# Rework of the hand-over from the memory-attention output projection into the first feed-forward group: right-operand sums moved to GpSimd, ScalarE copies and squares reordered, TensorE waits relaxed

A Trainium2 kernel in raw Bass, reviewed for correctness before it was run.

## The reference

~~~python
import jax, jax.numpy as jnp
from jax import lax
import numpy as np
D_MODEL = 1024
BATCH = 1
SEQ = 1024
DEPTH = 1
HEAD_DIM = 64
N_HEADS_DIL = 8
N_HEADS_SB = 8
DIL_WIDTH = N_HEADS_DIL * HEAD_DIM
SB_WIDTH = N_HEADS_SB * HEAD_DIM
DIL_PATTERNS = ((128, 1), (512, 4), (2048, 16))
BLOCK = 128
ROPE_THETA = 500000.0
ROPE_DIM = HEAD_DIM // 4
N_MEM = 256
N_HEADS_MEM = 4
MEM_HEAD_DIM = 128
MEM_WIDTH = N_HEADS_MEM * MEM_HEAD_DIM
D_FF = -(-(8 * D_MODEL) // (3 * 256)) * 256
IN_COLS = 3 * DIL_WIDTH + 3 * SB_WIDTH + 2 * D_MODEL
RMS_EPS = 1e-6
MAX_POS_OFFSET = 1024
kernel_name = "hybrid_dilated_stickbreak_gated_block"
def _rmsnorm(x, g):
    xf = x.astype(jnp.float32)
    y = xf * lax.rsqrt(jnp.mean(xf * xf, axis=-1, keepdims=True) + RMS_EPS)
    return (y * g.astype(jnp.float32)).astype(x.dtype)
def _partial_rope(x, positions):
    half = ROPE_DIM // 2
    inv_freq = ROPE_THETA ** (-jnp.arange(half, dtype=jnp.float32) / half)
    ang = positions.astype(jnp.float32)[:, None, :, None] * inv_freq
    cos, sin = jnp.cos(ang), jnp.sin(ang)
    xf = x.astype(jnp.float32)
    x1, x2 = xf[..., :half], xf[..., half:ROPE_DIM]
    out = jnp.concatenate([x1 * cos - x2 * sin, x2 * cos + x1 * sin, xf[..., ROPE_DIM:]], axis=-1)
    return out.astype(x.dtype)
def _dilated_pattern(q, k, v, window, dilation):
    B, H, S, hd = q.shape
    L = S // dilation
    n_back = window // dilation
    C = BLOCK
    nb = -(-L // C)
    Lp = nb * C
    def to_stream(t):
        t = t.reshape(B, H, L, dilation, hd).transpose(0, 1, 3, 2, 4)
        t = jnp.pad(t, ((0, 0), (0, 0), (0, 0), (0, Lp - L), (0, 0)))
        return t.reshape(B, H, dilation, nb, C, hd)
    def with_prev(t):
        prev = jnp.pad(t, ((0, 0), (0, 0), (0, 0), (1, 0), (0, 0), (0, 0)))[:, :, :, :-1]
        return jnp.concatenate([prev, t], axis=4)
    qs = to_stream(q)
    kb = with_prev(to_stream(k))
    vb = with_prev(to_stream(v)).astype(jnp.float32)
    s = jnp.einsum('bhrnqd,bhrnkd->bhrnqk', qs, kb,
                   preferred_element_type=jnp.float32) * (hd ** -0.5)
    i = jnp.arange(C)[:, None]
    j = jnp.arange(2 * C)[None, :]
    dist = C + i - j
    band = (dist >= 0) & (dist <= n_back)
    in_cur = j >= C
    blk = jnp.arange(nb)[:, None, None]
    valid = band[None] & ((blk > 0) | in_cur[None])
    s = jnp.where(valid, s, -jnp.inf)
    m = jnp.max(s, axis=-1, keepdims=True)
    p = jnp.exp(s - m)
    den = jnp.sum(p, axis=-1)
    o = jnp.einsum('bhrnqk,bhrnkd->bhrnqd', p, vb) / den[..., None]
    lse = m[..., 0] + jnp.log(den)
    def from_stream(t):
        rest = t.shape[5:]
        t = t.reshape((B, H, dilation, Lp) + rest)[:, :, :, :L]
        t = jnp.moveaxis(t, 2, 3)
        return t.reshape((B, H, S) + rest)
    return from_stream(o), from_stream(lse)
def _dilated_attention(q, k, v):
    outs, lses = [], []
    for window, dilation in DIL_PATTERNS:
        o, lse = _dilated_pattern(q, k, v, window, dilation)
        outs.append(o)
        lses.append(lse)
    alpha = jax.nn.softmax(jnp.stack(lses, axis=0), axis=0)
    return jnp.einsum('gbhs,gbhsd->bhsd', alpha, jnp.stack(outs, axis=0))
def _stick_breaking(q, k, v):
    B, H, S, hd = q.shape
    nb = S // BLOCK
    qb = q.reshape(B, H, nb, BLOCK, hd).transpose(2, 0, 1, 3, 4)
    vf = v.astype(jnp.float32)
    kpos = jnp.arange(S)
    def block(args):
        qi, bi = args
        z = jnp.einsum('bhqd,bhkd->bhqk', qi, k,
                       preferred_element_type=jnp.float32) * (hd ** -0.5)
        qpos = bi * BLOCK + jnp.arange(BLOCK)
        strict = kpos[None, :] < qpos[:, None]
        log1m = jnp.where(strict, jax.nn.log_sigmoid(-z), 0.0)
        between = lax.cumsum(log1m, axis=3, reverse=True) - log1m
        a = jnp.where(strict, jnp.exp(jax.nn.log_sigmoid(z) + between), 0.0)
        return jnp.einsum('bhqk,bhkd->bhqd', a, vf)
    o = lax.map(block, (qb, jnp.arange(nb)))
    return o.transpose(1, 2, 0, 3, 4).reshape(B, H, S, hd)
def _memory_attention(hn, mem_n, w_q, w_kv, w_o):
    B, S, _ = hn.shape
    q = (hn @ w_q).reshape(B, S, N_HEADS_MEM, MEM_HEAD_DIM)
    kv = mem_n @ w_kv
    k = kv[..., :MEM_WIDTH].reshape(B, N_MEM, N_HEADS_MEM, MEM_HEAD_DIM)
    v = kv[..., MEM_WIDTH:].reshape(B, N_MEM, N_HEADS_MEM, MEM_HEAD_DIM)
    s = jnp.einsum('bshd,bmhd->bhsm', q, k,
                   preferred_element_type=jnp.float32) * (MEM_HEAD_DIM ** -0.5)
    p = jax.nn.softmax(s, axis=-1)
    o = jnp.einsum('bhsm,bmhd->bshd', p, v.astype(jnp.float32))
    return o.reshape(B, S, MEM_WIDTH).astype(hn.dtype) @ w_o
def _swiglu(n, w_gate, w_up, w_down):
    return (jax.nn.silu(n @ w_gate) * (n @ w_up)) @ w_down
def setup_inputs(seed: int = 0) -> dict:
    key = jax.random.key(seed)
    ks = jax.random.split(key, 20)
    def w(k, shape):
        return jax.random.normal(k, shape, jnp.float32) * (shape[-2] ** -0.5)
    def gain(k, shape):
        return 1.0 + 0.01 * jax.random.normal(k, shape, jnp.float32)
    x = jax.random.normal(ks[0], (BATCH, SEQ, D_MODEL), jnp.float32)
    mem = jax.random.normal(ks[1], (BATCH, N_MEM, D_MODEL), jnp.float32)
    offs = jax.random.randint(ks[2], (BATCH, 1), 0, MAX_POS_OFFSET, dtype=jnp.int32)
    positions = offs + jnp.arange(SEQ, dtype=jnp.int32)[None, :]
    return {
        "x": x,
        "mem": mem,
        "positions": positions,
        "g_mix": gain(ks[3], (DEPTH, D_MODEL)),
        "w_in": w(ks[4], (DEPTH, D_MODEL, IN_COLS)),
        "w_up_a": w(ks[5], (DEPTH, DIL_WIDTH, D_MODEL)),
        "w_up_b": w(ks[6], (DEPTH, SB_WIDTH, D_MODEL)),
        "w_out": w(ks[7], (DEPTH, D_MODEL, D_MODEL)),
        "g_mem_q": gain(ks[8], (DEPTH, D_MODEL)),
        "g_mem_kv": gain(ks[9], (DEPTH, D_MODEL)),
        "w_q_mem": w(ks[10], (DEPTH, D_MODEL, MEM_WIDTH)),
        "w_kv_mem": w(ks[11], (DEPTH, D_MODEL, 2 * MEM_WIDTH)),
        "w_o_mem": w(ks[12], (DEPTH, MEM_WIDTH, D_MODEL)),
        "g_ffn": gain(ks[13], (DEPTH, D_MODEL)),
        "w_ffn_gate": w(ks[14], (DEPTH, D_MODEL, D_FF)),
        "w_ffn_up": w(ks[15], (DEPTH, D_MODEL, D_FF)),
        "w_ffn_down": w(ks[16], (DEPTH, D_FF, D_MODEL)),
        "g_final": gain(ks[17], (D_MODEL,)),
    }
def reference(x, mem, positions, g_mix, w_in, w_up_a, w_up_b, w_out, g_mem_q, g_mem_kv,
              w_q_mem, w_kv_mem, w_o_mem, g_ffn, w_ffn_gate, w_ffn_up, w_ffn_down, g_final):
    B, S, _ = x.shape
    split_at = list(np.cumsum([DIL_WIDTH, DIL_WIDTH, DIL_WIDTH,
                               SB_WIDTH, SB_WIDTH, SB_WIDTH, D_MODEL]))
    def heads(t, nh):
        return t.reshape(B, S, nh, HEAD_DIM).transpose(0, 2, 1, 3)
    def merge(t):
        return t.transpose(0, 2, 1, 3).reshape(B, S, -1).astype(x.dtype)
    h = x
    for l in range(DEPTH):
        n = _rmsnorm(h, g_mix[l])
        proj = n @ w_in[l]
        qa, ka, va, qb, kb, vb, gate_a, gate_b = jnp.split(proj, split_at, axis=-1)
        qa = _partial_rope(heads(qa, N_HEADS_DIL), positions)
        ka = _partial_rope(heads(ka, N_HEADS_DIL), positions)
        o_a = merge(_dilated_attention(qa, ka, heads(va, N_HEADS_DIL)))
        o_b = merge(_stick_breaking(heads(qb, N_HEADS_SB), heads(kb, N_HEADS_SB),
                                    heads(vb, N_HEADS_SB)))
        mixed = (jax.nn.sigmoid(gate_a) * (o_a @ w_up_a[l])
                 + jax.nn.sigmoid(gate_b) * (o_b @ w_up_b[l]))
        h = h + mixed @ w_out[l]
        h = h + _memory_attention(_rmsnorm(h, g_mem_q[l]), _rmsnorm(mem, g_mem_kv[l]),
                                  w_q_mem[l], w_kv_mem[l], w_o_mem[l])
        h = h + _swiglu(_rmsnorm(h, g_ffn[l]), w_ffn_gate[l], w_ffn_up[l], w_ffn_down[l])
    return _rmsnorm(h, g_final)
_drawn_inputs = setup_inputs
def setup_inputs(seed=0):
    import zlib
    import numpy as np
    out = dict(_drawn_inputs(seed))
    spreads = {}
    factors = {'g_mix': 8.0, 'g_mem_q': 8.0, 'g_mem_kv': 8.0, 'g_ffn': 7.79, 'g_final': 5.751}
    for name, (base, spread) in spreads.items():
        noise = np.random.default_rng([zlib.crc32(name.encode()), seed]).standard_normal(out[name].shape)
        drawn = base * np.exp(spread * noise) if base else spread * noise
        out[name] = __import__('jax').numpy.asarray(drawn.astype(out[name].dtype))
    for name, factor in factors.items():
        out[name] = (out[name] * factor).astype(out[name].dtype)
    return out
~~~

## The kernel before

This version passed the check below.

Parts that the change does not touch are left out, as marked.

~~~python
from contextlib import ExitStack
import concourse.bass as bass
from concourse import mybir
ALU = mybir.AluOpType
ACT = mybir.ActivationFunctionType
F32 = mybir.dt.float32
F32R = mybir.dt.float32r
I32 = mybir.dt.int32
AX_X = mybir.AxisListType.X
P = 128
T = 1024
D = 1024
KT = D // P
HALF = 512
NB = T // P
HD = 64
PAIRS = 4
NM = 256
MH = 4
FF = 2816
FPAIRS = FF // P // 2
EPS = 1e-6
EARLY_H = 5
TINY = -1.0e30
NEG_MAX = -3.0e38
TILES_IN = 10
CHUNK = 3
CHUNKS_DOWN = 3
DOWN_GROUPS = CHUNKS_DOWN * KT // 2
CW = CHUNK * P
SEVEN_PAIRS = CHUNK * CHUNKS_DOWN
N_TILES = PAIRS * TILES_IN + KT + KT + MH + 2 * MH + KT // 2 + 4 * FPAIRS + 2 * DOWN_GROUPS + 4
G_MIX, G_MEMQ, G_MEMKV, G_FFN, G_FINAL = (KT * n for n in range(5))
LEFT = {"A11": 0, "S1": 1, "S2": 2, "S4": 3, "S3": 4, "A12": 5, "A22": 6}
SPLIT_AS = tuple(LEFT)
QUARTERS = ("A11", "A21", "A22", "A12")
RIGHT = ("B11", "T1", "T2", "B22", "T3", "B21", "T4")
SLOT = (0, 1, 2, 3, 0, 1, 2)
MADE = {"T3": 1, "T1": 2, "T2": 3, "T4": 4}
GROUPS = 2 * FPAIRS
SNAP_BANK = (6, 7, 4, 5)
PLACES = 34
LOADS = 12
CELLS = 4 + 7 * SEVEN_PAIRS + 4
HI_CELLS = {1: {"C": (25, 26, 27), "D": (28, 29, 30)}, 2: {"C": (31, 32, 33), "D": (34, 35, 36)},
# ... lines 46 to 49 left out
LO_CELLS = {0: {"A": (16, 17, 18), "C": (19, 20, 21), "D": (22, 23, 24)},
# ... lines 51 to 55 left out
LO_PLAIN = ((4, 5), (6, 7), (8, 9), (), (), (10, 11), (12, 13), (14, 15))
# ... lines 57 to 67 left out
CHUNKS = chunks_of("A", range(NB)) + chunks_of("B", reversed(range(NB)))
N_CHUNKS = len(CHUNKS)
N_A = N_CHUNKS // 2
LAG = 3
SLOTS = N_CHUNKS + LAG + 1
QUERIES = 2 * NB
# ... lines 74 to 125 left out
ROUND = Plan(("KB", "QB", "QA", "KA", "VB", "VA", "G0", "G1", "G2", "G3"),
             [3] * 6 + [2] * 6 + [3, 2, 3, 2, 3, 2, 2, 3, 2] + [1] * 6 + [2], {"TB": (12, 14), "TA": (18, 20)})
LIFT = 4
LAST = Plan(("KB", "QB", "VB", "G0", "G1", "G2", "G3", *[f"U{n}" for n in range(LIFT)]),
            [2] * 21 + [4, 4, 3, 3, 4, 3, 3], {"TB": (10, 12)})
PASSES_END = LAST.end[("G3", 1)]
LOAD_A = {2: (0,), 13: (1, 2), 17: (3,)}
HI_A = {5: 0, 16: 1, 17: 2, 19: 3}
LOAD_B = {PASSES_END + 2 + n: KT // 2 + n for n in range(3)}
RAW = {"QA": 0, "KA": 1, "VA": 2, "KB": 0, "QB": 1, "VB": 2, "G0": 0, "G1": 1, "G2": 0, "G3": 1}
SPLIT_NUMBER = {"KB": 3, "QB": 4, "QA": 5, "KA": 6, "TB": 3, "TA": 5}
HEAD_TILES = 3
HEAD_UNITS = 2 * HEAD_TILES
HEAD = ("K0", "QA", "KA", "VA", "K1", "K2", "K3", "V0", "V1", "V2", "V3")
HEAD_BANK = {"QA": 0, "KA": 2, "VA": 4}
KV_BANK = (6, 7, 6, 1, 2, 3, 6, 7)
def blk(n, size=P):
    return slice(n * size, (n + 1) * size)
def build(nc, xT, memT, positions, gains, weights, ident_d, rope_d, bias_d, mask_d, outT):
    with ExitStack() as ctx:
        gates_d = nc.dram_tensor("gates_scratch", [2 * KT, P, T], F32, kind="Internal").ap()
        kv_d = nc.dram_tensor("memory_kv_scratch", [4, P, T], F32, kind="Internal").ap()
        o_d = nc.dram_tensor("o_scratch", [KT, P, T], F32, kind="Internal").ap()
        a_d = nc.dram_tensor("hidden_scratch", [FPAIRS, 7, P, HALF], F32, kind="Internal").ap()
        def sem(name):
            return ctx.enter_context(nc.semaphore(name))
        def keep(name, shape, dt):
            return ctx.enter_context(nc.sbuf_tensor(name, shape, dt))
# ... lines 154 to 156 left out
        with ExitStack() as p:
            ua_hi, ua_lo = (p.enter_context(nc.sbuf_tensor(n, [P, KT, T], F32)) for n in ("ua_hi", "ua_lo"))
# ... lines 159 to 167 left out
        def phase(*tensors):
            with ExitStack() as p:
                return [p.enter_context(nc.sbuf_tensor(n, s, d)) for n, s, d in tensors]
# ... lines 171 to 241 left out
        ps = ctx.enter_context(nc.psum_tensor("ps", [P, 8, HALF], F32))
# ... lines 243 to 290 left out
        B_MIX = 0
        B_ROUND = B_MIX + HEAD_UNITS
        BANKS_ROUND = 2 * len(ROUND.names)
        B_GATED = B_ROUND + (PAIRS - 1) * BANKS_ROUND + 2 * len(LAST.names)
        B_PASSES = B_GATED - 2 * LIFT
        B_UP_B = B_GATED + 2 * LIFT
        B_OUT = B_UP_B + 2 * KT
        B_QM = B_OUT + 2 * KT
        B_OM = B_QM + 2 * MH
        B_FF = B_OM + 2 * KT
        B_END = B_FF + 2 * KT
        W_MIX = 2 * MH
        W_GATED = W_MIX + PAIRS * TILES_IN
        W_OUT = W_GATED + KT
        W_QM = W_OUT + KT
        W_OM = W_QM + MH
        W_FF = W_OM + KT // 2
        W_DOWN = W_FF + 7 * GROUPS
        W_RING = W_DOWN + 2
        W_END = W_RING + 7 * DOWN_GROUPS
        T_DOWN = W_FF + 2 * GROUPS
        T_PLAIN = T_DOWN + 2 * DOWN_GROUPS
        assert W_FF % 2 == 0 and T_PLAIN + 4 == N_TILES
        NORM_AT = KT + 1
        SUMMED = KT - 2
        POOL_NORMS = ((0, range(3, SUMMED)), (1, range(3, SUMMED)))
        DVE_NORMS = ((0, 1, 2, 6, 7), (0, 1, 2, 6, 7))
        def apart(eng):
            eng.nop(nofuse=True)
        HU = NB // 2
        MU = MH * HU
        Q_PASSES = {HU * (t - 2) + 2 + slot: [(t, n // 3, n % 3) for n in ns]
# ... lines 323 to 325 left out
        OM_PARTS = {11: (0, range(1)), 12: (0, range(1, 2)), 13: (1, range(1)), 14: (1, range(1, 2)),
# ... lines 327 to 329 left out
        def _(sp):
# ... lines 331 to 381 left out
            for g in range(GROUPS):
# ... lines 383 to 394 left out
                if g:
                    sp.wait_ge(w_split, split_before + 6)
                    sp.wait_ge(t_made, 4 * g)
                    sp.dma_start(stage[:, 0, HALF:], weights[tile][:, HALF:]).then_inc(b21_in, 16)
            sp.wait_ge(a_out, 112 * SEVEN_PAIRS + 80)
            load_cells(range(8), True)
            sp.wait_ge(t_made, 4 * GROUPS)
            sp.wait_ge(w_split, W_DOWN - 1)
            load_plain(0)
            load_cells(range(8, 12), True)
            sp.wait_ge(w_split, W_DOWN)
            load_plain(1)
            load_cells(range(12, 28), True)
            store_hidden(FPAIRS - 1)
            late = {4: (range(38, 41), range(41, 59)), 8: (range(59, 62), range(62, 71))}
            for d in range(DOWN_GROUPS):
                g, tile = GROUPS + d, T_DOWN + 2 * d
                split_before = W_RING + 7 * (d - 1)
                sp.wait_ge(w_split, split_before + 4 if d else W_DOWN + 1)
                sp.dma_start(stage[:, 0, 0:CW], weights[tile][:, 0:CW]).then_inc(b11_in, 16)
                if d == 0:
                    sp.dma_start(stage[:, 0, HALF:HALF + CW], weights[tile][:, HALF:HALF + CW]).then_inc(b21_in, 16)
                    sp.wait_ge(w_split, W_DOWN + 2)
                sp.dma_start(stage[:, 1, :], weights[tile + 1]).then_inc(f2_in, 16)
                if d in late:
                    load_cells(late[d][0])
                if d:
                    sp.wait_ge(w_split, split_before + 6)
                    sp.wait_ge(t_made, 4 * g)
                    sp.dma_start(stage[:, 0, HALF:HALF + CW], weights[tile][:, HALF:HALF + CW]).then_inc(b21_in, 16)
                if d == 0:
                    sp.wait_ge(c_read, 3 * GROUPS)
                    sp.wait_ge(a_out, 112 * SEVEN_PAIRS + 144)
                    load_cells(range(28, 34))
                if d == 1:
                    load_cells(range(34, 38))
                if d in late:
                    load_cells(late[d][1])
            sp.wait_ge(w_split, W_END - 1)
            sp.wait_ge(t_made, 4 * (GROUPS + DOWN_GROUPS))
            load_plain(2)
            sp.wait_ge(w_split, W_END)
            load_plain(3)
            for n, k in enumerate(DVE_NORMS[0]):
# ... lines 439 to 441 left out
            for half, ks in POOL_NORMS:
                for k in ks:
                    made += 1
                    sp.wait_ge(out_ready_p, made)
                    sp.dma_start(outT[k][:, blk(half, HALF)], h[:, k, blk(half, HALF)]).then_inc(out_done, 16)
        @block.gpsimd
        def _(pool):
            def split(b, loaded, tile_free, number):
                pool.wait_ge(w_in_s[b], loaded)
                if tile_free is not None:
                    pool.wait_ge(w_begun, tile_free)
                apart(pool)
                for part in range(2):
                    at = blk(part, HALF)
                    ins = pool.tensor_scalar(w_hi[:, b, at], stage[:, b, at], 1.0, 1.0, ALU.mult, ALU.mult)
                ins.then_inc(w_rounded, 1)
                pool.wait_ge(w_rounded, number)
                for part in range(4):
                    at = blk(part, 2 * P)
                    ins = pool.tensor_tensor(w_lo[:, b, at], stage[:, b, at], w_hi[:, b, at].bitcast(F32), ALU.subtract)
                ins.then_inc(w_split, 1)
            for t in range(len(HEAD)):
                pool.wait_ge(w_rounded, t + 1)
                for part in range(4):
                    at = blk(part, 2 * P)
                    ins = pool.tensor_tensor(w_lo[:, t % 2, at], stage[:, t % 2, at], w_hi[:, t % 2, at].bitcast(F32), ALU.subtract)
                ins.then_inc(w_split, 1)
            t = len(HEAD)
            split(t % 2, 16 * (t // 2 + 1), t, t + 1)
            with pool.Fori((t + 1) // 2, W_FF // 2 - 1) as i:
                for b in range(2):
                    split(b, i * 16 + 16, i * 2 + b, i * 2 + (b + 1))
            def add_square(q):
                part = rms[:, blk(q % 4 in (1, 2), HALF)]
                pool.wait_ge(squared, 2 * KT + q + 1)
                pool.wait_ge(summed, 2 * KT + q + 1)
                pool.tensor_tensor(part, part, sq[:, blk(q % 2, HALF)], ALU.add).then_inc(summed, 1)
            for b in range(2):
                pool.wait_ge(w_rounded, W_FF - 1 + b)
                for part in range(4):
                    at = blk(part, 2 * P)
                    ins = pool.tensor_tensor(w_lo[:, b, at], stage[:, b, at], w_hi[:, b, at].bitcast(F32), ALU.subtract)
                ins.then_inc(w_split, 1)
                for q in (range(3), range(3, 8))[b]:
                    add_square(q)
            with pool.Fori(0, GROUPS) as g:
                for pos, name in enumerate(RIGHT):
                    b, c = ring(pos)
                    pool.wait_ge(w_rounded, g * 7 + (W_FF + pos + 1))
                    for part in range(2):
                        at = slice(c + part * 2 * P, c + (part + 1) * 2 * P)
                        ins = pool.tensor_tensor(w_lo[:, b, at], right(name)[:, blk(part, 2 * P)],
                                                 w_hi[:, b, at].bitcast(F32), ALU.subtract)
                    ins.then_inc(w_split, 1)
            def first_split(nth, number):
                for part in range(4):
                    if part == 0:
                        pool.wait_ge(d_rounded, nth)
                    if part == 2:
                        pool.wait_ge(w_rounded, number)
                    at = blk(part, 2 * P)
                    ins = pool.tensor_tensor(w_lo[:, 0, at], stage[:, 0, at], w_hi[:, 0, at].bitcast(F32), ALU.subtract)
                ins.then_inc(w_split, 1)
            first_split(1, W_DOWN + 1)
            split(1, W_FF // 2 * 16 + 16, W_DOWN + 1, W_DOWN + 2)
            for e in range(7 * DOWN_GROUPS):
                b, c = e % 4 // 2, e % 2 * HALF
                pool.wait_ge(w_rounded, W_RING + e + 1)
                for part in range(2):
                    at = slice(c + part * CW // 2, c + (part + 1) * CW // 2)
                    ins = pool.tensor_tensor(w_lo[:, b, at], right(RIGHT[e % 7])[:, blk(part, CW // 2)],
                                             w_hi[:, b, at].bitcast(F32), ALU.subtract)
                ins.then_inc(w_split, 1)
            first_split(2, W_END + 1)
            split(1, W_FF // 2 * 16 + 32, W_END + 1, W_END + 2)
            for half in range(2):
                part = rms[:, blk(half, HALF)]
                for n in range(SUMMED):
                    pool.wait_ge(tail_squared, KT * half + n + 1)
                    if half or n:
                        pool.wait_ge(tail_summed, SUMMED * half + n)
                    pool.tensor_tensor(part, part, sq[:, blk(n % 2, HALF)], ALU.add).then_inc(tail_summed, 1)
            gained_so_far = 0
            for half, ks in POOL_NORMS:
                pool.wait_ge(rms_ready, 5 + 2 * half)
                for k in ks:
                    hk = h[:, k, blk(half, HALF)]
                    gained_so_far += 1
                    pool.wait_ge(gained, gained_so_far)
                    pool.tensor_tensor(hk, hk, rms[:, blk(half, HALF)], ALU.mult).then_inc(out_ready_p, 1)
        @block.tensor
        def _(pe):
            def passes(bank, units, mv_hi, mv_lo, which, ks, first, last, wait=None):
                n = 0
                total = len(which) * len(ks)
                for p in which:
                    w = w_lo if p == 2 else w_hi
                    mv = mv_lo if p == 1 else mv_hi
                    for k in ks:
                        if wait and p != 2 and k in (ks[0], ks[-1]):
                            made, count = wait[p]
                            pe.wait_ge(made, count + (k == ks[-1]))
                        b, c = units(k)
                        ins = pe.matmul(bank, w[:, b, c:c + P], mv(k), start=(first and n == 0),
# ... lines 546 to 550 left out
            def begin_tile(number):
                pe.wait_ge(w_split, number)
            def product(bank, b, half, which=(0, 1, 2), hi=None, lo=None, wait=None):
                hi, lo = hi or n_hi, lo or n_lo
# ... lines 555 to 562 left out
            def unit_pass(tile_number, buffer, half, p, banks_read):
                if p == 0:
                    if half == 0:
                        pe.wait_ge(w_rounded, tile_number)
                    pe.wait_ge(bank_free, banks_read)
                if p == 2 and half == 0:
# ... lines 569 to 891 left out
            for n in range(KT // 2):
                if n:
                    pe.wait_ge(w_rounded, W_OM + n + 1)
                for c in range(4):
                    if n:
# ... lines 897 to 906 left out
            def seven(g, up, first=False):
                y, z, x = (3, 4, 5) if up else (0, 1, 2)
                for pos, (bank, opening, closing) in enumerate((
                        (y, True, False), (z, True, False), (y, False, False), (z, False, True),
                        (y, False, False), (x, True, True), (y, False, True))):
                    name = ("A11", "S1", "S2", "S4", "S3", "A12", "A22")[pos]
                    b, c = ring(pos)
                    pe.wait_ge(w_rounded, g * 7 + (W_FF + pos + 1))
                    if pos == 0 and not first:
                        pe.wait_ge(c_read, g * 3 - 3)
                    if pos in (2, 3, 4, 6):
                        pe.wait_ge(snapped, g * 4 + {2: 1, 3: 2, 4: 3, 6: 4}[pos])
                    for p, w in enumerate((w_hi, w_hi, w_lo)):
                        if p == 2:
                            pe.wait_ge(w_split, g * 7 + (W_FF + pos + 1))
                        for k in range(4):
                            if first and not up and k in (0, 3) and p < 2:
                                made = 7 * k + SPLIT_AS.index(name) + 1 if k else 21
                                pe.wait_ge((nhi_ready, nlo_ready)[p], 2 * KT + made)
                            ins = pe.matmul(ps[:, bank, :], w[:, b, c + k * P:c + (k + 1) * P], left(name, k)[p == 1],
                                            start=(opening and p == 0 and k == 0), stop=(closing and p == 2 and k == 3), skip_group_check=True)
                            if p == 0 and k == 0:
                                ins.then_inc(w_begun, 1)
                    ins.then_inc(prod, 1)
                    if first and not up and pos == 4:
                        mean(4 * KT + 1)
            seven(0, False, True)
            seven(1, True, True)
            with pe.Fori(1, FPAIRS) as i:
                seven(i * 2, False)
                seven(i * 2 + 1, True)
            def halves(first, half):
                return lambda k: cell(first + 2 * k + half)[0], lambda k: cell(first + 2 * k + half)[1]
            pe.wait_ge(a_lo_s, 4)
            for n in range(KT):
                b = n // 4
                if n % 4 == 0:
                    pe.wait_ge(w_rounded, W_DOWN + b + 1)
                for half in range(2):
                    c = 2 * n + half
                    if c in (0, 3):
                        pe.wait_ge(c_read, 3 * GROUPS - (0 if c else 3))
                    pe.wait_ge(bank_free, B_FF + c - 3)
                    unit = ps[:, c % 4, :], lambda k: (b, k * HALF + (n % 4) * P), *halves(0, half)
# ... lines 951 to 959 left out
            def seven_down(d):
                g, y, z, x = GROUPS + d, d % 2, 2, 3
                for pos, (bank, opening, closing) in enumerate((
# ... lines 963 to 966 left out
                    first = 4 + 21 * (d // (KT // 2)) + CHUNK * pos
                    pe.wait_ge(w_rounded, W_RING + e + 1)
                    if pos == 0 and d < 2:
                        pe.wait_ge(bank_free, B_FF + 14)
# ... lines 971 to 976 left out
                    if pos in (2, 3, 4, 6):
                        pe.wait_ge(snapped, g * 4 + {2: 1, 3: 2, 4: 3, 6: 4}[pos])
                    for p, w in enumerate((w_hi, w_hi, w_lo)):
                        if p == 2:
                            pe.wait_ge(w_split, W_RING + e + 1)
                        if d % (KT // 2) == 0 and p < 2:
                            pe.wait_ge((a_hi_s, a_lo_s)[p], first + CHUNK)
                        for k in range(CHUNK):
                            ins = pe.matmul(ps[:, bank, :], w[:, b, c + k * P:c + (k + 1) * P], cell(first + k)[p == 1],
                                            start=(opening and p == 0 and k == 0),
                                            stop=(closing and p == 2 and k == CHUNK - 1), skip_group_check=True)
                            if p == 0 and k == 0:
                                ins.then_inc(w_begun, 1)
                    ins.then_inc(prod, 1)
            for d in range(DOWN_GROUPS):
                seven_down(d)
# ... lines 993 to 1026 left out
        def _(act):
# ... lines 1028 to 1252 left out
            STEPS_ACT = steps[0]
# ... lines 1254 to 1312 left out
            def next_operand(j, number, g, banks):
# ... lines 1314 to 1317 left out
                apart(act)
                act.activation(nj, hj, ACT.Copy, scale=gj).then_inc(nhi_ready, 1)
                act.wait_ge(summed, number + (KT + 1))
                apart(act)
# ... lines 1322 to 1334 left out
            for s in range(MU + 4):
# ... lines 1336 to 1354 left out
                if s % HU == 2 and s // HU + 1 < MH:
                    q_round(s // HU + 1)
            def right_hi(g, pos, first=False):
                name = RIGHT[pos]
                if first and pos < 4:
                    act.wait_ge(w_begun, W_FF + pos // 2)
                elif pos < 3:
                    act.wait_ge(w_begun, g * 7 + (W_FF - 7 + pos + 4 + 2))
                elif pos == 3:
                    act.wait_ge(w_begun, g * 7 + (W_FF - 7 + 3 + 2))
                else:
                    act.wait_ge(w_begun, g * 7 + (W_FF + pos - 4 + 2))
                if name[0] == "T":
                    act.wait_ge(t_made, g * 4 + MADE[name])
                else:
                    act.wait_ge({"B11": b11_in, "B21": b21_in, "B22": f2_in}[name], g * 16 + 16)
                b, c = ring(pos)
                act.activation(w_hi[:, b, c:c + HALF], right(name), ACT.Copy).then_inc(w_rounded, 1)
            def residual(n, c):
                j, half = n + 4 * (c // 2), c in (1, 2)
                return h[:, j, blk(half, HALF)], gain[:, G_FFN + j:G_FFN + j + 1]
            def square(n, c):
                q = 4 * n + c
                act.wait_ge(summed, 2 * KT + 1 + max(0, q - 1))
                act.activation(sq[:, blk(q % 2, HALF)], residual(n, c)[0], ACT.Square).then_inc(squared, 1)
            def left_hi(n, name, c=None):
                hi, _ = left(name, n)
                if c is None:
                    act.wait_ge(sum_s, 4 * n + {"S1": 2, "S2": 2, "S3": 3, "S4": 4}[name])
                    act.activation(hi, unrounded(name, n), ACT.Copy).then_inc(nhi_ready, 1)
                else:
                    act.wait_ge(bank_free, B_OM + 4 * n + c + 1)
                    src, g = residual(n, c)
                    act.activation(hi, src, ACT.Copy, scale=g).then_inc(nhi_ready, 1)
            def om_weights(b):
                act.wait_ge(w_in_s[b], W_FF // 2 * 16)
                act.wait_ge(w_begun, W_FF - 2 + b)
                act.activation(w_hi[:, b, :], stage[:, b, :], ACT.Copy).then_inc(w_rounded, 1)
            for n in range(4):
                if n == 2:
                    om_weights(1)
                left_hi(n, "A11", 0)
                src, g = residual(n, 1)
                act.wait_ge(bank_free, B_OM + 4 * n + 2)
                act.activation(unrounded("S3", n), src, ACT.Copy, scale=g).then_inc(n21_s, 1)
                if n == 1:
                    square(0, 0)
                    square(0, 1)
                if n == 3:
                    right_hi(0, 0, True)
                left_hi(n, "S1")
                if n == 0:
                    om_weights(0)
                if n == 3:
                    right_hi(0, 1, True)
                left_hi(n, "S2")
                left_hi(n, "S4")
                left_hi(n, "S3")
                left_hi(n, "A12", 3)
                left_hi(n, "A22", 2)
                if n == 1:
                    square(0, 2)
                    square(0, 3)
                if n == 2:
                    for c in range(4):
                        square(1, c)
            def snapshot(g, up, which, pos, first=False):
                act.wait_ge(prod, g * 7 + (pos + 1))
                if which == 0 and not first:
                    act.wait_ge(c_read, g * 3 - 1)
                bank = 3 * up + (which == 1)
                act.activation(snap[:, which, :], ps[:, bank, :], ACT.Copy).then_inc(snapped, 1)
            def silu(g, f):
                if f:
                    act.wait_ge(tile1_made, g + 1)
                else:
                    act.wait_ge(c_read, g * 3 + 3)
                act.activation(g_f[:, f, :], g_f[:, f, :], ACT.Silu).then_inc(silu_ready, 1)
            def group(g, up, first=False, ending=False):
                begun = first and not up
                snapshot(g, up, 0, 0, begun)
                right_hi(g, 4)
                if begun:
                    square(2, 2)
                    square(2, 3)
                snapshot(g, up, 1, 1)
                right_hi(g, 5)
                if begun:
                    square(3, 0)
                    square(3, 1)
                snapshot(g, up, 2, 2)
                right_hi(g, 6)
                if begun:
                    square(3, 2)
                    square(3, 3)
                snapshot(g, up, 3, 4)
                if ending:
                    plain_hi(W_FF // 2 * 16 + 16, W_DOWN, range(2))
                    return
                right_hi(g + 1, 0)
                if begun:
                    factors(3)
                    act.preload_act_table(ACT.Silu)
                right_hi(g + 1, 1)
                if not up:
                    silu(g, 1)
                right_hi(g + 1, 2)
                right_hi(g + 1, 3)
                if not up:
                    silu(g, 0)
            def cells_hi(cells):
                for i in cells:
                    o = operand_of(i)
                    act.wait_ge(a_in[o % LOADS], loaded(o))
                    act.activation(cell(i)[0], cell(i)[1].bitcast(F32), ACT.Copy).then_inc(a_hi_s, 1)
            def plain_hi(loaded, number, cells):
                act.wait_ge(w_in_s[0], loaded)
                act.wait_ge(w_begun, number - 1)
                act.activation(w_hi[:, 0, 0:HALF], stage[:, 0, 0:HALF], ACT.Copy).then_inc(d_rounded, 1)
                cells_hi(cells)
                act.wait_ge(w_begun, number)
                act.activation(w_hi[:, 0, HALF:], stage[:, 0, HALF:], ACT.Copy).then_inc(w_rounded, 1)
            def down_hi(d, pos):
                e, g, name = 7 * d + pos, GROUPS + d, RIGHT[pos]
                if e < 2:
                    act.wait_ge(w_begun, W_RING)
                else:
                    act.wait_ge(w_begun, W_RING + max(1, e - 2))
                if name[0] == "T":
                    act.wait_ge(t_made, g * 4 + MADE[name])
                else:
                    act.wait_ge({"B11": b11_in, "B21": b21_in, "B22": f2_in}[name], g * 16 + 16)
                b, c = e % 4 // 2, e % 2 * HALF
                act.activation(w_hi[:, b, c:c + CW], right(name)[:, 0:CW], ACT.Copy).then_inc(w_rounded, 1)
            def down_group(d):
                g, cells = GROUPS + d, HI_CELLS.get(d, {})
                def copy(which, pos):
                    act.wait_ge(prod, g * 7 + (pos + 1))
                    if d:
                        act.wait_ge(h_grown, 7 * (d - 1) + (1, 2, 3, 5)[which])
                    else:
                        act.wait_ge(c_read, 3 * GROUPS)
                    bank = 2 if which == 1 else d % 2
                    act.activation(ps[:, SNAP_BANK[which], :], ps[:, bank, :], ACT.Copy).then_inc(snapped, 1)
                copy(0, 0)
                down_hi(d, 4)
                cells_hi(cells.get("A", ()))
                copy(1, 1)
                down_hi(d, 5)
                cells_hi(cells.get("B", ()))
                copy(2, 2)
                down_hi(d, 6)
                cells_hi(cells.get("C", ()))
                copy(3, 4)
                if d + 1 == DOWN_GROUPS:
                    plain_hi(W_FF // 2 * 16 + 32, W_END - 1, ())
                    return
                down_hi(d + 1, 0)
                down_hi(d + 1, 1)
                cells_hi(cells.get("D", ()))
                down_hi(d + 1, 2)
                cells_hi(cells.get("E", ()))
                down_hi(d + 1, 3)
            right_hi(0, 2, True)
            right_hi(0, 3, True)
            square(2, 0)
            square(2, 1)
            group(0, False, True)
            group(1, True, True)
            with act.Fori(1, FPAIRS - 1) as i:
                group(i * 2, False)
                group(i * 2 + 1, True)
            group(GROUPS - 2, False)
            group(GROUPS - 1, True, ending=True)
            cells_hi(range(2, 13))
            down_hi(0, 0)
            down_hi(0, 1)
            cells_hi(range(13, 25))
            down_hi(0, 2)
            down_hi(0, 3)
            for d in range(DOWN_GROUPS):
                down_group(d)
# ... lines 1537 to 1565 left out
        def _(dve):
# ... lines 1567 to 1803 left out
            LINKS = 4 + N_A + 4 + QUERIES + 4
# ... lines 1805 to 1930 left out
            def grow(n, c):
                dve.wait_ge(bank_full, B_OM + 4 * n + c + 1)
                hj, _ = residual(n, c)
                dve.tensor_tensor(hj, ps[:, c, :], hj, ALU.add).then_inc(bank_free, 1)
            def add_square(n, c):
                q = 4 * n + c
                part = rms[:, blk(c in (1, 2), HALF)]
# ... lines 1938 to 1944 left out
            def left_lo(n, name, c=None):
                hi, lo = left(name, n)
                dve.wait_ge(nhi_ready, 2 * KT + 7 * n + SPLIT_AS.index(name) + 1)
                if c is None:
                    ins = dve.tensor_tensor(lo, unrounded(name, n), hi.bitcast(F32), ALU.subtract)
                else:
                    hj, g = residual(n, c)
                    ins = dve.scalar_tensor_tensor(lo, hj, g, hi.bitcast(F32), ALU.mult, ALU.subtract)
                ins.then_inc(nlo_ready, 1)
            def right_sum(g, name, before=None, w=HALF):
                to = right(name)[:, 0:w]
                if name == "T3":
                    dve.wait_ge(f2_in, g * 16 + 16)
                    if before is not None:
                        dve.wait_ge(w_split, before - 7 + 5)
                    ins = dve.tensor_tensor(to, right("B22")[:, 0:w], right("B12")[:, 0:w], ALU.subtract)
                elif name == "T1":
                    dve.wait_ge(b11_in, g * 16 + 16)
                    ins = dve.tensor_tensor(to, right("B12")[:, 0:w], right("B11")[:, 0:w], ALU.subtract)
                elif name == "T2":
                    dve.wait_ge(t_made, g * 4 + 1)
                    ins = dve.scalar_tensor_tensor(to, right("T3")[:, 0:w], -1.0, right("B11")[:, 0:w], ALU.mult, ALU.subtract)
                else:
                    dve.wait_ge(b21_in, g * 16 + 16)
                    dve.wait_ge(t_made, g * 4 + 3)
                    if before is not None:
                        dve.wait_ge(w_split, before)
                    ins = dve.tensor_tensor(to, right("B21")[:, 0:w], right("T2")[:, 0:w], ALU.add)
                ins.then_inc(t_made, 1)
            for n in range(4):
                if n == 3:
                    for name in ("T3", "T1", "T2"):
                        right_sum(0, name)
                grow(n, 0)
                grow(n, 1)
                left_lo(n, "A11", 0)
                grow(n, 2)
                dve.wait_ge(n21_s, n + 1)
                left_sum(n, "S1", 2, "S3", ALU.add)
                dve.wait_ge(sum_s, 4 * n + 1)
                left_sum(n, "S2", 0, "S1", ALU.subtract)
                left_sum(n, "S3", 0, "S3", ALU.subtract)
                left_lo(n, "S1")
                left_lo(n, "S2")
                grow(n, 3)
                dve.wait_ge(nhi_ready, 2 * KT + 7 * n + SPLIT_AS.index("S2") + 1)
                left_sum(n, "S4", 3, "S2", ALU.add)
                left_lo(n, "S4")
# ... lines 1993 to 2004 left out
            def hidden_sums(p, stored):
                dve.wait_ge(a_out, stored)
                a11, a21, a22 = u_f[:, 0, 0:HALF], u_f[:, 0, HALF:], u_f[:, 1, HALF:]
                dve.wait_ge(c_read, p * 6 + 6)
                dve.tensor_tensor(sq[:, 0:HALF], a21, a22, ALU.add).then_inc(hid_sum, 1)
                dve.wait_ge(hid_sum, p * 4 + 1)
                dve.tensor_tensor(sq[:, HALF:], a11, sq[:, 0:HALF], ALU.subtract).then_inc(hid_sum, 1)
                dve.tensor_tensor(a21, a11, a21, ALU.subtract).then_inc(hid_sum, 1)
            def hidden_last(p, stored):
                dve.wait_ge(a_out, stored)
                dve.wait_ge(hid_sum, p * 4 + 3)
                dve.tensor_tensor(sq[:, 0:HALF], u_f[:, 1, 0:HALF], sq[:, HALF:], ALU.add).then_inc(hid_sum, 1)
            def group(g, up, first=False, ending=False, sums=None):
                y, z, x = (3, 4, 5) if up else (0, 1, 2)
                dst = u_f if up else g_f
# ... lines 2020 to 2033 left out
                elif sums is not None:
                    hidden_sums(sums, sums * 112 + 16)
                dve.wait_ge(prod, g * 7 + 4)
                dve.wait_ge(snapped, g * 4 + 3)
                dve.tensor_tensor(dst[:, 1, 0:HALF], snap[:, 2, :], ps[:, z, :], ALU.add).then_inc(c_read, 1)
                if not ending:
                    right_sum(g + 1, "T3", g * 7 + (W_FF + 7))
                    right_sum(g + 1, "T1", g * 7 + (W_FF + 7))
                dve.wait_ge(snapped, g * 4 + 4)
                dve.tensor_tensor(dst[:, 1, HALF:], snap[:, 3, :], snap[:, 1, :], ALU.add).then_inc(c22_made, 1)
                if not ending:
                    right_sum(g + 1, "T2", g * 7 + (W_FF + 7))
# ... lines 2046 to 2048 left out
                if up:
                    dve.wait_ge(gr_made, g + 1)
                dve.wait_ge(c_read, g * 3 + 1)
                scale(1, 0)
                dve.wait_ge(c22_made, g + 1)
                scale(1, 1).then_inc(tile1_made, 1)
                if ending:
                    cells_lo(range(2))
                dve.wait_ge(prod, g * 7 + 6)
                dve.tensor_tensor(dst[:, 0, 0:HALF], snap[:, 0, :], ps[:, x, :], ALU.add).then_inc(c_read, 1)
                if ending:
                    cells_lo(range(2, 4))
                else:
                    right_sum(g + 1, "T4", g * 7 + (W_FF + 7))
                dve.wait_ge(c_read, g * 3 + 2)
                scale(0, 0)
                dve.wait_ge(prod, g * 7 + 7)
# ... lines 2066 to 2194 left out
def kernel(**inputs):
# ... lines 2196 to 2212 left out
    args = [nc.dram_tensor(f"{n}_in", v.shape, mybir.dt.from_np(v.dtype), kind="ExternalInput").ap()
            for n, v in arrays.items()]
    out = nc.dram_tensor("out_t", (KT, P, T), F32, kind="ExternalOutput").ap()
# ... lines 2216 to 2219 left out
~~~

## The change

The change shortens the gap between the last output-projection tiles and the first seven-product feed-forward group. GpSimd now forms T3, T1 and T2 of group 0, relieving VectorE. ScalarE rounds the first right operands and takes the first snapshot earlier, and defers four more squares into group 0. TensorE waits only for the left operands each product needs, and `mean` moves one product later to match the later squares.

~~~diff
--- before.py
+++ after.py
@@ -481,19 +481,37 @@
                 for part in range(4):
                     at = blk(part, 2 * P)
                     ins = pool.tensor_tensor(w_lo[:, b, at], stage[:, b, at], w_hi[:, b, at].bitcast(F32), ALU.subtract)
                 ins.then_inc(w_split, 1)
-                for q in (range(3), range(3, 8))[b]:
+                for q in (range(3), range(3, 4))[b]:
                     add_square(q)
-            with pool.Fori(0, GROUPS) as g:
-                for pos, name in enumerate(RIGHT):
-                    b, c = ring(pos)
-                    pool.wait_ge(w_rounded, g * 7 + (W_FF + pos + 1))
-                    for part in range(2):
-                        at = slice(c + part * 2 * P, c + (part + 1) * 2 * P)
-                        ins = pool.tensor_tensor(w_lo[:, b, at], right(name)[:, blk(part, 2 * P)],
-                                                 w_hi[:, b, at].bitcast(F32), ALU.subtract)
-                    ins.then_inc(w_split, 1)
+            def right_split(g, pos):
+                b, c = ring(pos)
+                pool.wait_ge(w_rounded, g * 7 + (W_FF + pos + 1))
+                for part in range(2):
+                    at = slice(c + part * 2 * P, c + (part + 1) * 2 * P)
+                    ins = pool.tensor_tensor(w_lo[:, b, at], right(RIGHT[pos])[:, blk(part, 2 * P)],
+                                             w_hi[:, b, at].bitcast(F32), ALU.subtract)
+                ins.then_inc(w_split, 1)
+            pool.wait_ge(b11_in, 16)
+            pool.wait_ge(f2_in, 16)
+            pool.tensor_tensor(right("T3"), right("B22"), right("B12"), ALU.subtract).then_inc(t_made, 1)
+            pool.wait_ge(t_made, 1)
+            pool.tensor_tensor(right("T1"), right("B12"), right("B11"), ALU.subtract).then_inc(t_made, 1)
+            pool.wait_ge(t_made, 2)
+            pool.tensor_tensor(right("T2"), right("T1"), right("B22"), ALU.subtract).then_inc(t_made, 1)
+            add_square(4)
+            right_split(0, 0)
+            add_square(5)
+            right_split(0, 1)
+            add_square(6)
+            right_split(0, 2)
+            add_square(7)
+            for pos in range(3, 7):
+                right_split(0, pos)
+            with pool.Fori(1, GROUPS) as g:
+                for pos in range(7):
+                    right_split(g, pos)
             def first_split(nth, number):
                 for part in range(4):
                     if part == 0:
                         pool.wait_ge(d_rounded, nth)
@@ -920,16 +938,15 @@
                         if p == 2:
                             pe.wait_ge(w_split, g * 7 + (W_FF + pos + 1))
                         for k in range(4):
                             if first and not up and k in (0, 3) and p < 2:
-                                made = 7 * k + SPLIT_AS.index(name) + 1 if k else 21
-                                pe.wait_ge((nhi_ready, nlo_ready)[p], 2 * KT + made)
+                                pe.wait_ge((nhi_ready, nlo_ready)[p], 2 * KT + 7 * max(k, 2) + SPLIT_AS.index(name) + 1)
                             ins = pe.matmul(ps[:, bank, :], w[:, b, c + k * P:c + (k + 1) * P], left(name, k)[p == 1],
                                             start=(opening and p == 0 and k == 0), stop=(closing and p == 2 and k == 3), skip_group_check=True)
                             if p == 0 and k == 0:
                                 ins.then_inc(w_begun, 1)
                     ins.then_inc(prod, 1)
-                    if first and not up and pos == 4:
+                    if first and not up and pos == 5:
                         mean(4 * KT + 1)
             seven(0, False, True)
             seven(1, True, True)
             with pe.Fori(1, FPAIRS) as i:
@@ -1389,77 +1406,87 @@
             def om_weights(b):
                 act.wait_ge(w_in_s[b], W_FF // 2 * 16)
                 act.wait_ge(w_begun, W_FF - 2 + b)
                 act.activation(w_hi[:, b, :], stage[:, b, :], ACT.Copy).then_inc(w_rounded, 1)
+            def snapshot(g, up, which, pos, first=False):
+                act.wait_ge(prod, g * 7 + (pos + 1))
+                if which == 0 and not first:
+                    act.wait_ge(c_read, g * 3 - 1)
+                bank = 3 * up + (which == 1)
+                act.activation(snap[:, which, :], ps[:, bank, :], ACT.Copy).then_inc(snapped, 1)
             for n in range(4):
                 if n == 2:
                     om_weights(1)
+                if n == 3:
+                    right_hi(0, 0, True)
                 left_hi(n, "A11", 0)
                 src, g = residual(n, 1)
                 act.wait_ge(bank_free, B_OM + 4 * n + 2)
                 act.activation(unrounded("S3", n), src, ACT.Copy, scale=g).then_inc(n21_s, 1)
                 if n == 1:
                     square(0, 0)
                     square(0, 1)
-                if n == 3:
-                    right_hi(0, 0, True)
                 left_hi(n, "S1")
                 if n == 0:
                     om_weights(0)
                 if n == 3:
                     right_hi(0, 1, True)
                 left_hi(n, "S2")
+                if n == 3:
+                    right_hi(0, 2, True)
                 left_hi(n, "S4")
                 left_hi(n, "S3")
+                if n == 3:
+                    snapshot(0, False, 0, 0, True)
                 left_hi(n, "A12", 3)
                 left_hi(n, "A22", 2)
                 if n == 1:
                     square(0, 2)
                     square(0, 3)
                 if n == 2:
-                    for c in range(4):
-                        square(1, c)
-            def snapshot(g, up, which, pos, first=False):
-                act.wait_ge(prod, g * 7 + (pos + 1))
-                if which == 0 and not first:
-                    act.wait_ge(c_read, g * 3 - 1)
-                bank = 3 * up + (which == 1)
-                act.activation(snap[:, which, :], ps[:, bank, :], ACT.Copy).then_inc(snapped, 1)
+                    square(1, 0)
+                    square(1, 1)
             def silu(g, f):
                 if f:
                     act.wait_ge(tile1_made, g + 1)
                 else:
                     act.wait_ge(c_read, g * 3 + 3)
                 act.activation(g_f[:, f, :], g_f[:, f, :], ACT.Silu).then_inc(silu_ready, 1)
             def group(g, up, first=False, ending=False):
                 begun = first and not up
-                snapshot(g, up, 0, 0, begun)
+                if not begun:
+                    snapshot(g, up, 0, 0)
                 right_hi(g, 4)
+                if begun:
+                    square(1, 2)
+                    square(1, 3)
+                snapshot(g, up, 1, 1)
+                right_hi(g, 5)
+                if begun:
+                    square(2, 0)
+                    square(2, 1)
+                snapshot(g, up, 2, 2)
+                right_hi(g, 6)
                 if begun:
                     square(2, 2)
                     square(2, 3)
-                snapshot(g, up, 1, 1)
-                right_hi(g, 5)
-                if begun:
-                    square(3, 0)
-                    square(3, 1)
-                snapshot(g, up, 2, 2)
-                right_hi(g, 6)
-                if begun:
-                    square(3, 2)
-                    square(3, 3)
                 snapshot(g, up, 3, 4)
                 if ending:
                     plain_hi(W_FF // 2 * 16 + 16, W_DOWN, range(2))
                     return
+                if begun:
+                    for c in range(4):
+                        square(3, c)
                 right_hi(g + 1, 0)
+                right_hi(g + 1, 1)
                 if begun:
                     factors(3)
                     act.preload_act_table(ACT.Silu)
-                right_hi(g + 1, 1)
+                    right_hi(g + 1, 2)
                 if not up:
                     silu(g, 1)
-                right_hi(g + 1, 2)
+                if not begun:
+                    right_hi(g + 1, 2)
                 right_hi(g + 1, 3)
                 if not up:
                     silu(g, 0)
             def cells_hi(cells):
@@ -1514,12 +1541,9 @@
                 cells_hi(cells.get("D", ()))
                 down_hi(d + 1, 2)
                 cells_hi(cells.get("E", ()))
                 down_hi(d + 1, 3)
-            right_hi(0, 2, True)
             right_hi(0, 3, True)
-            square(2, 0)
-            square(2, 1)
             group(0, False, True)
             group(1, True, True)
             with act.Fori(1, FPAIRS - 1) as i:
                 group(i * 2, False)
@@ -1971,11 +1995,8 @@
                         dve.wait_ge(w_split, before)
                     ins = dve.tensor_tensor(to, right("B21")[:, 0:w], right("T2")[:, 0:w], ALU.add)
                 ins.then_inc(t_made, 1)
             for n in range(4):
-                if n == 3:
-                    for name in ("T3", "T1", "T2"):
-                        right_sum(0, name)
                 grow(n, 0)
                 grow(n, 1)
                 left_lo(n, "A11", 0)
                 grow(n, 2)
~~~

## The check

The check is the build for the chip, then a run in the instruction-level simulator with its race detector on. The run must end, and the outputs must be finite and agree with the reference within bounds. The ways it can end:

A. it passes
B. a data race: two accesses to the same memory (SBUF, PSUM or DRAM) that nothing orders, a PSUM bank conflict among them
C. a semaphore race: a wait that different increments can meet, or an increment or clear that is not ordered with a wait and can change what the wait sees
D. deadlock or hang: instructions wait on each other for ever, whether the build finds the cycle, the simulator stops, or the run times out
E. NaN or inf turns up in an output or on the way
F. wrong values: finite, but they differ from the reference by more than the check allows
G. a read of memory that was never written or still holds another tile's data, or an access out of bounds
H. the build refuses the kernel: no space, an operand or instruction that the hardware rules do not allow, or a check of the builder such as low-precision accumulation
I. the chip stops the program with an error

## The review, before the run

**T sums on GpSimd.**
- The algebra agrees: T1 − B22 = B12 − B11 − B22, and the old −T3 − B11 gives the same. Only rounding differs.
- The waits are `b11_in` 16, `f2_in` 16, then `t_made` 1 and 2.
- VectorE's T4 waits for `t_made` 3, so no VectorE increment can meet the GpSimd waits.
- Group 1's T3 waits for `w_split` W_FF+5. This is behind every GpSimd read of group 0's T1, T3, B12 and B22. Safe.

**Squares.**
- Square q needs add q−2. Adds 0–7 are on GpSimd. The rest must be VectorE's, in lines not shown.
- `add_square(6)` needs square 6, which ScalarE issues after `right_hi(0, 4)`. That needs `w_begun` W_FF+2, so product 0 must be finished, which needs `right_split(0, 0)`. GpSimd has already issued that split.
- `add_square(7)` follows `right_split(0, 2)`, whose `w_rounded` is already there.
- Squares 12–15 now follow the snapshot of product 4. `mean` moved behind product 5, which needs none of them.
- `right_hi(1, 1)` needs `w_begun` W_FF+7, product 6's first matmul. That is behind `mean`, and all squares come earlier on ScalarE. No cycle found.
- One remainder: `right_hi(0, 6)` needs T4 and now stands before squares 10 and 11. VectorE must make T4 before adding square 10, and that line is not shown.

**Left operands.**
- `7 * max(k, 2) + SPLIT_AS.index(name) + 1` at k=0 covers n=0, 1 and the needed piece of n=2. At k=3 it covers n=3.
- ScalarE's order A11, S1, S2, S4, S3, A12, A22 matches `SPLIT_AS`. Safe.

**Early snapshot.** It waits for `prod` 1, and product 2 waits for `snapped` 1. It still follows ScalarE's wait for `sum_s` 16, so VectorE's earlier work is as well ordered as before.

**PSUM banks at the hand-over (least trusted).** The projection's product (n, c) lies in bank c, because `grow` reads `ps[:, c, :]`. `seven(0, False, True)` uses banks 0, 1 and 2. Its `c_read` wait is skipped for `first`, and `seven` contains no `bank_free` wait.

In the old code bank 0 was protected indirectly:
- ScalarE ran `left_hi(3, "A11", 0)`, which waits for `bank_free` B_OM+13, that is `grow(3, 0)`. It then waited for B_OM+14.
- Only after both did it issue `right_hi(0, 0, True)`.
- So `w_rounded` W_FF+1 implied that VectorE had drained banks 0 and 1.

The change moves `right_hi(0, 0, True)` in front of `left_hi(3, "A11", 0)`. What TensorE now holds before product 0's first matmul:
- `w_rounded` W_FF+1. Behind it are `b11_in`, `w_begun` W_FF, and ScalarE's work through n=2.
- `nhi_ready` 2·KT+15, which is A11 of n=2.
- Presumably `bank_free` up to B_OM+12 from reusing banks inside the projection, which is `grow(2, 3)`.

None of these reaches `grow(3, 0)`, which is B_OM+13. The first wait that does is `nhi_ready` 2·KT+22 at k=3. By then the k=0, 1, 2 matmuls have written bank 0, the first with `start=True`. VectorE may still be reading the (3, 0) result there.

The distance is not comfortable in time either. After `grow(2, 3)`, VectorE still has S4's sum and several low-part subtractions before `grow(3, 0)`. TensorE has only product (3, 3) left once that bank is free. The Trainium skill's PSUM page says that the chip does not arbitrate two engines on one bank and quadrant, so a semaphore must order them.

The other banks hold:
- Bank 1: `right_hi(0, 1)` still follows the B_OM+14 wait.
- Bank 2: `w_rounded` W_FF+6 follows `left_hi(3, "A22", 2)`.
- Bank 3: it is behind `left_hi(3, "A12", 3)`.

Only an unseen `bank_free` wait at the end of the projection loop would save bank 0.

Chances: A 22%, B 60%, C 2%, D 9%, E 1%, F 3%, G 1%, H 1%, I 1%.

Forecast: B

## The result

The version failed with a data race.

~~~text
PsumBankConflict: PSUM bank conflict (core 0): PE WRITE(ps) and the earlier DVE READ(ps) both use PSUM bank 0, partitions 0-31, and nothing orders them: the earlier instruction is DVE instruction #1131 and engine PE is only synchronized with DVE instructions through #1126. Two engines may not access one 2048-byte PSUM bank within the same 32-partition quadrant at the same time, reads included and whether or not their bytes overlap (here partitions 0-127 on DVE and 0-127 on PE): the bank is one single-ported RAM per partition and the hardware does not arbitrate. On trn2 the NEFF runs to completion and NRT reports TRAINIUM_NC_ERROR_TYPE_PSUM_COLLISION (NRT_EXEC_COMPLETED_WITH_ERR, code 1004), a colliding read can return corrupted data and a colliding Activation or DVE write is mostly dropped; measured for every pairing of a PE write, an Activation read or write and a DVE read or write in one block, clean across quadrants and across banks. Order the two with a semaphore wait, or put them on different banks. (neuron-cc's scheduler fences such pairs, in a pass concourse does not run; Tile serializes the accesses to each PSUM bank.)
Prior Instruction I-11241 : DVE TensorTensor wait:S[bank_full]>=149 out=[dt.float32@h_set+3072:[[8192, 128], [1, 512]]] in=[dt.float32@ps_set:[[4096, 128], [1, 512]], dt.float32@h_set+3072:[[8192, 128], [1, 512]]] op=AluOpType.add  update:S[bank_free]++1
Current Instruction I-5087 :  PE Matmult wait:S[nhi_ready]>=31 out=[dt.float32@ps_set:[[4096, 128], [1, 512]]] in=[dt.float32r@n_hi_set:[[8192, 128], [1, 512]], dt.float32r@w_hi_set:[[2048, 128], [1, 128]]] start_tensor_calc=True stop_tensor_calc=False tile_size=(128, 128) tile_position=(0, 0)  update:S[w_begun]++1
~~~

## The repair

A later version passed the same check. Against the failing version:

~~~diff
--- before.py
+++ after.py
@@ -926,18 +926,20 @@
                 y, z, x = (3, 4, 5) if up else (0, 1, 2)
                 for pos, (bank, opening, closing) in enumerate((
                         (y, True, False), (z, True, False), (y, False, False), (z, False, True),
                         (y, False, False), (x, True, True), (y, False, True))):
                     name = ("A11", "S1", "S2", "S4", "S3", "A12", "A22")[pos]
                     b, c = ring(pos)
                     pe.wait_ge(w_rounded, g * 7 + (W_FF + pos + 1))
                     if pos == 0 and not first:
                         pe.wait_ge(c_read, g * 3 - 3)
+                    if pos < 2 and first and not up:
+                        pe.wait_ge(bank_free, B_OM + 13 + pos)
                     if pos in (2, 3, 4, 6):
                         pe.wait_ge(snapped, g * 4 + {2: 1, 3: 2, 4: 3, 6: 4}[pos])
                     for p, w in enumerate((w_hi, w_hi, w_lo)):
                         if p == 2:
                             pe.wait_ge(w_split, g * 7 + (W_FF + pos + 1))
                         for k in range(4):
                             if first and not up and k in (0, 3) and p < 2:
                                 pe.wait_ge((nhi_ready, nlo_ready)[p], 2 * KT + 7 * max(k, 2) + SPLIT_AS.index(name) + 1)
                             ins = pe.matmul(ps[:, bank, :], w[:, b, c + k * P:c + (k + 1) * P], left(name, k)[p == 1],
~~~

## Why

**Which two instructions.** The DVE instruction waits for `bank_full` 149. The constants give B_ROUND = 6, B_GATED = 6 + 3·20 + 22 = 88, B_UP_B = 96, B_OUT = 112, B_QM = 128 and B_OM = 136. `grow` waits for `B_OM + 4 * n + c + 1`, so 149 is `grow(3, 0)`. Its output `h_set+3072` agrees: j = 3, half 0. It reads `ps[:, 0, :]`, which is bank 0.

The PE instruction waits for `nhi_ready` 31. That is `2 * KT + 7 * max(k, 2) + SPLIT_AS.index(name) + 1` = 16 + 14 + 0 + 1, for A11 at k = 0 and p = 0. With `start_tensor_calc=True` it is the first matmul of `seven(0, False, True)`, which opens bank 0.

**Why it was ordered before.** `seven` skips its `c_read` wait for `first` and, in the lines shown, had no wait on `bank_free`. The only guard on bank 0 was indirect. ScalarE ran `left_hi(3, "A11", 0)`, which waits for `bank_free` B_OM + 13 = 149, the increment of `grow(3, 0)`. The S3 copy then waited for 150. Only after both came `right_hi(0, 0, True)`. So the `w_rounded` value W_FF + 1, which TensorE awaits at pos 0, implied that bank 0 had been read.

**What broke it.** The change moves `right_hi(0, 0, True)` to the top of the n = 3 trip, in front of `left_hi(3, "A11", 0)`. W_FF + 1 now covers ScalarE's work only through n = 2. The first wait that reaches `grow(3, 0)` is the one at k = 3, for `nhi_ready` 2·KT + 22. By then k = 0, 1 and 2 have been issued into bank 0. The tool says the same: PE is synchronized with DVE through #1126, and the read is #1131.

The relaxed left-operand wait did not cause this. The old k = 0 count, 2·KT + 21, also stops at the last piece of n = 2, one short of A11 of n = 3. Moreover, `right_hi(0, 0, True)` follows all of n = 2 on ScalarE, so W_FF + 1 already implies that count. The moved T sums, the squares, the early snapshot and the later `mean` do not touch this order either.

**The repair.** The lines are `if pos < 2 and first and not up:` and `pe.wait_ge(bank_free, B_OM + 13 + pos)`. At pos 0 TensorE waits for 149, the increment attached to `grow(3, 0)` itself, before any matmul of the group. That is a direct order between reader and writer, so it cures the race and does not merely quiet the check. It adds no cycle: the wait of `grow(3, 0)` itself is only for TensorE's projection product, which stands earlier in TensorE's program, and the later version ran to its end.

At pos 1 the wait is for 150, `grow(3, 1)`, which guards bank 1. By the code shown this is redundant: `right_hi(0, 1, True)` still follows ScalarE's wait for B_OM + 14. The early start of B11's rounding is kept, and the later version passed.

**Not settled.** The evidence does not name #1126. The sum for S4 of n = 2, which ScalarE awaits through `sum_s`, would fit, but the lines after it in VectorE's loop are left out. Moving `right_hi(0, 0, True)` back would also restore the order; this is not run.

## On a chip

Yes, if the two accesses meet in time: the Trainium skill's PSUM page and the tool message both say that a PE write against a VectorE read in one bank and quadrant is not arbitrated, ends with status 1004 and can return wrong data to the read. By the code, a late `grow(3, 0)` could also find its projection result overwritten by the `start` matmul. No chip run is shown, so whether they overlap in practice is open; in the simulator the read came earlier.

## The review in hindsight

The review was right, in letter, bank and pair of instructions. The deciding step was to ask what each producer's count implied about the previous user of the bank: "So `w_rounded` W_FF+1 implied that VectorE had drained banks 0 and 1", followed by listing what TensorE holds after the move and finding that "None of these reaches `grow(3, 0)`, which is B_OM+13." The tool's `bank_full` 149 and `nhi_ready` 31 are exactly that read and that matmul.

Its finding that bank 1 was still covered by the B_OM + 14 wait also stands, although the repair guards bank 1 directly.

One thing was left unsaid. The old k = 0 count of 21 would not have protected bank 0 either, so the move of `right_hi(0, 0, True)` alone accounts for the fault. The remark on timing was not needed: the checker objects to the missing order, and it lists the read as the earlier of the two.

## What to carry to other kernels

When a producer's step is moved earlier, list everything its semaphore used to imply through program order on that engine, not only the operand it announces. A PSUM bank handed from one phase to the next needs an order, before the next phase's first matmul into it, that reaches the last access of every other engine to that bank within the same 32-partition quadrants. Where an opening trip skips the usual wait for a free bank, find what replaces it and compare its count with the last reader's increment. Waiting on that reader's own increment does not depend on the order of steps on a third engine, though its count must be checked again if the reader's own order changes; an implication through a third engine can be lost when that engine's steps move.
